# A change to a kernel

A Trainium2 kernel in Tile for eight cores. Each change is traced through the code before it is run; then its result is given, and at the end why.

## The inputs

From the reference program:

~~~python
D_MODEL = 2048
BATCH = 1
SEQ = 256
DEPTH = 1
GDN_HEADS = 8
GDN_HEAD_DIM = 128
GDN_WIDTH = GDN_HEADS * GDN_HEAD_DIM
CONV_WIDTH = 4
GDN_CHUNK = 64
MOBA_HEADS = 8
MOBA_HEAD_DIM = 128
MOBA_WIDTH = MOBA_HEADS * MOBA_HEAD_DIM
MOBA_BLOCK = 256
MOBA_TOPK = 3
MOBA_QCHUNK = 128
NORM_EPS = 1e-6
NEG_INF = -1e30
SPLITS = (3 * GDN_WIDTH, GDN_WIDTH, GDN_HEADS, GDN_HEADS, 3 * MOBA_WIDTH, MOBA_WIDTH, D_MODEL, D_MODEL)
IN_WIDTH = 3 * GDN_WIDTH + GDN_WIDTH + 2 * GDN_HEADS + 3 * MOBA_WIDTH + MOBA_WIDTH + 2 * D_MODEL
kernel_name = "hybrid_gdn_moba_gated_merge"
_drawn_inputs = setup_float32
def setup_float32(seed: int = 0) -> dict:
    key = jax.random.key(0)
    ks = jax.random.split(key, 12)
    f32 = jnp.float32
    x = jax.random.normal(ks[0], (BATCH, SEQ, D_MODEL), f32)
    pre_norm_w = 1.0 + 0.05 * jax.random.normal(ks[1], (DEPTH, D_MODEL), f32)
    w_in = jax.random.normal(ks[2], (DEPTH, D_MODEL, IN_WIDTH), f32) * (D_MODEL ** -0.5)
    conv_w = jax.random.normal(ks[3], (DEPTH, CONV_WIDTH, 3 * GDN_WIDTH), f32) * (CONV_WIDTH ** -0.5)
    a_log = jnp.log(jax.random.uniform(ks[4], (DEPTH, GDN_HEADS), f32, minval=1.0, maxval=16.0))
    dt = jnp.exp(jax.random.uniform(ks[5], (DEPTH, GDN_HEADS), f32, minval=np.log(1e-3), maxval=np.log(1e-1)))
    dt_bias = dt + jnp.log(-jnp.expm1(-dt))
    gdn_norm_w = 1.0 + 0.05 * jax.random.normal(ks[6], (DEPTH, GDN_HEAD_DIM), f32)
    w_branch_a = jax.random.normal(ks[7], (DEPTH, GDN_WIDTH, D_MODEL), f32) * (GDN_WIDTH ** -0.5)
    w_branch_b = jax.random.normal(ks[8], (DEPTH, MOBA_WIDTH, D_MODEL), f32) * (MOBA_WIDTH ** -0.5)
    w_out = jax.random.normal(ks[9], (DEPTH, D_MODEL, D_MODEL), f32) * (D_MODEL ** -0.5)
    post_norm_w = 1.0 + 0.05 * jax.random.normal(ks[10], (DEPTH, D_MODEL), f32)
    return {"x": x, "pre_norm_w": pre_norm_w, "w_in": w_in, "conv_w": conv_w, "a_log": a_log,
            "dt_bias": dt_bias, "gdn_norm_w": gdn_norm_w, "w_branch_a": w_branch_a,
            "w_branch_b": w_branch_b, "w_out": w_out, "post_norm_w": post_norm_w}
def setup_float32(seed=0):
    import zlib
    import numpy as np
    out = dict(_drawn_inputs(seed))
    spreads = {}
    factors = {}
    for name, (base, spread) in spreads.items():
        noise = np.random.default_rng([zlib.crc32(name.encode()), seed]).standard_normal(out[name].shape)
        drawn = base * np.exp(spread * noise) if base else spread * noise
        out[name] = __import__('jax').numpy.asarray(drawn.astype(out[name].dtype))
    for name, factor in factors.items():
        out[name] = (out[name] * factor).astype(out[name].dtype)
    return out
def setup_inputs():
    return {k: jnp.asarray(v).astype(jnp.bfloat16) for k, v in setup_float32(0).items()}
~~~

## The kernel

This version passes the check below.

~~~python
from concourse import mybir
import concourse.bass as bass
from concourse.libnrt import (
    TRN2_NUM_CORES_PER_NODE as NODE,
    PhysicalAddress,
    get_dma_mask_from_physical,
    logical_to_physical_core_id,
)
from concourse.kernels.custom_comms.operand import DstId, remote_transfer
ALU = mybir.AluOpType
ACTF = mybir.ActivationFunctionType
AX = mybir.AxisListType
BF = mybir.dt.bfloat16
F32 = mybir.dt.float32
F16 = mybir.dt.float16
SYNC = mybir.DependencyInfo(mybir.DependencyClass.Sync, mybir.DependencyReason.DATA)
NEG = -1e30
EPS = 1e-6
MESH = ("core_a", "core_b", "hbm")
def input_shard_spec():
    return {
        "w_branch_a": (None, None, MESH),
        "w_branch_b": (None, None, MESH),
        "w_out": (None, None, MESH),
        "post_norm_w": (None, MESH),
        "a_log": (None, MESH),
        "dt_bias": (None, MESH),
    }
def pair_plan(node_id_4):
    phys = [logical_to_physical_core_id(lg, node_id_4, trn_type="TRN2") for lg in range(NODE)]
    out = {}
    for lg, ps in enumerate(phys):
        taken, writes = 0, []
        for pd in phys[lg - lg % 2:lg - lg % 2 + 2]:
            free = get_dma_mask_from_physical(ps, pd) & ~taken
            mine = [e for e in range(16) if free >> e & 1][:8]
            assert len(mine) == 8
            m = sum(1 << e for e in mine)
            taken |= m
            writes.append((pd, m))
        out[ps] = (lg % 2, writes)
    return out
def root_plan(node_id_4):
    phys = [logical_to_physical_core_id(lg, node_id_4, trn_type="TRN2") for lg in range(NODE)]
    out = {}
    for lg, ps in enumerate(phys):
        pd = phys[lg - lg % 8]
        free = get_dma_mask_from_physical(ps, pd)
        mine = [e for e in range(16) if free >> e & 1][:8]
        assert len(mine) == 8
        out[ps] = (lg % 8, pd, sum(1 << e for e in mine))
    return out
def kernel(tc, ins, outs):
    nc = tc.nc
    x = ins["x"][0]
    w_in = ins["w_in"][0].rearrange("(k p) c -> p k c", p=128)
    groups = [list(range(8))]
    pairs = [pair_plan(i) for i in range(2)]
    roots = [root_plan(i) for i in range(2)]
    n_arms = NODE if pairs[0] == pairs[1] and roots[0] == roots[1] else 4 * NODE
    with tc.sbuf_pool(name="sb", bufs=1) as sb, tc.psum_pool(name="ps", bufs=1) as ps, tc.manual_schedule():
        mixer(tc, nc, ins, outs, x, w_in, groups, pairs, roots, n_arms, sb, ps)
def mixer(tc, nc, ins, outs, x, w_in, groups, pairs, roots, n_arms, sb, ps):
    def T(shape, dt, name, **kw):
        return sb.tile(shape, dt, name=name, **kw)
    BUFS = {"tr": 1, "pj": 3, "g": 4}
    def P(shape, tag, name, dt=F32):
        return ps.tile(shape, dt, name=name, tag=tag, bufs=BUFS[tag])
    flying = []
    def load(out, in_, depth=3, eng=nc.sync):
        d = eng.dma_start(out=out, in_=in_)
        if len(flying) >= depth:
            e = flying[-depth]
            tc.add_manual_dep(d.ins, e.ins.name, SYNC, reason="DMA turn")
        flying.append(d)
        return d
    nc.scalar.preload_act_table_set("natural_log_exp_and_others")
    prow = T([16, 128], BF, "prow")
    nc.scalar.dma_start(out=prow[:], in_=ins["pre_norm_w"][0].rearrange("(k p) -> k p", p=128))
    xt = T([128, 2, 2048], BF, "xt")
    xr = x.rearrange("(t p) d -> p t d", p=128)
    def load_x(c, eng):
        load(xt[:, :, c * 512:(c + 1) * 512], xr[:, :, c * 512:(c + 1) * 512], 8, eng)
    load_x(0, nc.sync)
    load_x(1, nc.sync)
    load_x(2, nc.sync)
    load_x(3, nc.sync)
    pid = nc.sync.partition_id()
    par = pid % 2
    pc0 = (pid // 2) * 256
    W = {}
    quarters = [(4 * q, 4) for q in range(4)]
    def load_w(name, col, parts, depth=3):
        if name not in W:
            W[name] = T([128, 16, 256], BF, name)
        for k, n in parts:
            load(W[name][:, k:k + n, :], w_in[:, k:k + n, bass.ds(col, 256)], depth)
    load_w("w1", pc0 + 1024 + par * 1024, ((0, 2), (2, 2), (4, 3), (7, 3), (10, 3), (13, 3)), 8)
    wba = T([128, 16, 16], BF, "wba")
    load(wba[:], w_in[:, :, 4096:4112], 8)
    sc2 = T([128, 2], BF, "sc2")
    nc.sync.dma_start(out=sc2[:, 0:1], in_=ins["a_log"][:, :].to_broadcast([128, 1]))
    nc.sync.dma_start(out=sc2[:, 1:2], in_=ins["dt_bias"][:, :].to_broadcast([128, 1]))
    load_w("w2", pc0 + par * 3072, quarters, 5)
    load_w("w3", pc0 + 4112 + par * 1024, quarters)
    load_w("w4", pc0 + 4112 + 2048 + par * 1024, quarters)
    load_w("wga", pid * 256 + 8208, quarters)
    wa = T([128, 8, 256], BF, "wa")
    war = ins["w_branch_a"][0].rearrange("(h p) c -> p h c", p=128)
    wb = T([128, 8, 256], BF, "wb")
    wbr = ins["w_branch_b"][0].rearrange("(h p) c -> p h c", p=128)
    load_w("wgb", pid * 256 + 8208 + 2048, quarters)
    for h in range(2):
        load(wa[:, 4 * h:4 * h + 4, :], war[:, 4 * h:4 * h + 4, :])
    for h in range(2):
        load(wb[:, 4 * h:4 * h + 4, :], wbr[:, 4 * h:4 * h + 4, :])
    wo = T([128, 16, 256], BF, "wo")
    wor = ins["w_out"][0].rearrange("(h p) c -> p h c", p=128)
    for h in range(4):
        load(wo[:, h * 4:(h + 1) * 4, :], wor[:, h * 4:(h + 1) * 4, :])
    pnw = T([128, 256], BF, "pnw")
    load(pnw[:], ins["post_norm_w"][:, :].to_broadcast([128, 256]))
    ones_b = T([128, 128], BF, "ones_b")
    nc.gpsimd.memset(ones_b[:], 1.0)
    identb = T([128, 128], BF, "identb")
    nc.gpsimd.affine_select(out=identb[:], in_=ones_b[:], pattern=[[-1, 128]], compare_op=ALU.is_equal,
                            fill=0.0, base=0, channel_multiplier=1)
    ones_f = T([128, 128], F32, "ones_f")
    nc.vector.memset(ones_f[:], 1.0)
    zb = T([128, 128], BF, "zb")
    nc.vector.memset(zb[:], 0.0)
    half_p = T([128, 2], F32, "half_p")
    nc.vector.memset(half_p[:], 0.5)
    half_n = T([128, 2], F32, "half_n")
    nc.vector.memset(half_n[:], -0.5)
    eps2 = T([128, 2], F32, "eps2")
    nc.vector.memset(eps2[:], EPS)
    rows = T([16, 128], BF, "rows")
    nc.vector.memset(rows[:], 0.0)
    rec = [T([128, 2, 260], BF, f"rec{i}") for i in range(4)]
    nc.vector.memset(rec[0][:, :, 0:4], 0.0)
    nc.vector.memset(rec[1][:, :, 0:4], 0.0)
    ev_a = T([128, 8, 256], BF, "ev_a")
    ev_b = T([128, 8, 256], BF, "ev_b")
    ev_m = T([128, 8, 256], BF, "ev_m")
    ev_n = [T([128, 8, 128], BF, f"ev_n{t}") for t in range(2)]
    ev_y = [T([128, 17, 65], F32, f"ev_y{c}") for c in range(2)]
    for e in ev_y:
        nc.vector.memset(e[:, 0:16, :], 0.0)
        nc.vector.memset(e[:, 16:17, :], 4 * EPS)
    pid_v = nc.vector.partition_id()
    warm = P([128, 128], "g", "warm")
    for i in range(19):
        nc.tensor.matmul(warm[:], lhsT=identb[:], rhs=identb[:], start=(i == 0), stop=(i == 18))
    pid_p = nc.gpsimd.partition_id()
    for s in (1, 2, 0):
        nc.gpsimd.dma_start(out=rows[4 * s:4 * s + 4, :],
                            in_=ins["conv_w"][0][:, bass.ds(pid_p * 128 + s * 1024, 128)])
    nc.gpsimd.dma_start(out=rows[12:13, :], in_=ins["gdn_norm_w"][:, :])
    cc_cm = tc.collective(replica_groups=groups, sems=13,
                          shared_outs=[r[:] for r in (*rec, ev_a, ev_b, ev_m, *ev_n, *ev_y)])
    cc = cc_cm.__enter__()
    tri_b = T([128, 128], BF, "tri_b")
    nc.gpsimd.affine_select(out=tri_b[:], in_=ones_b[:], pattern=[[1, 128]], compare_op=ALU.is_ge,
                            fill=0.0, base=0, channel_multiplier=-1)
    m_incl = T([128, 128], BF, "m_incl")
    nc.gpsimd.affine_select(out=m_incl[:], in_=zb[:], pattern=[[-1, 128]], compare_op=ALU.is_ge,
                            fill=NEG, base=0, channel_multiplier=1)
    tri_s = T([128, 128], F32, "tri_s")
    nc.gpsimd.affine_select(out=tri_s[:], in_=ones_f[:], pattern=[[1, 128]], compare_op=ALU.is_gt,
                            fill=0.0, base=0, channel_multiplier=-1)
    bd = T([128, 128], BF, "bd")
    bv = bd[:].rearrange("p (n b) -> p n b", b=16)
    nc.gpsimd.affine_select(out=bv, in_=ones_b[:].rearrange("p (n b) -> p n b", b=16), pattern=[[-16, 8], [0, 16]],
                            compare_op=ALU.is_ge, fill=0.0, base=0, channel_multiplier=1)
    nc.gpsimd.affine_select(out=bv, in_=bv, pattern=[[16, 8], [0, 16]],
                            compare_op=ALU.is_ge, fill=0.0, base=15, channel_multiplier=-1)
    bdc = T([128, 128], BF, "bdc")
    nc.gpsimd.tensor_tensor(bdc[:], ones_b[:], bd[:], ALU.subtract)
    identh = T([128, 128], F16, "identh")
    nc.gpsimd.tensor_copy(identh[:], identb[:])
    pcol = T([128, 16], F32, "pcol")
    ssx = T([128, 3, 2], F32, "ssx")
    junk = T([128, 1024], BF, "junk")
    hT = T([128, 16, 256], BF, "hT")
    def turn(c):
        pt = P([128, 4, 256], "g", f"pt{c}", BF)
        for k in range(4):
            for t in range(2):
                nc.tensor.transpose(pt[:, k, t * 128:(t + 1) * 128],
                                    xt[:, t, (4 * c + k) * 128:(4 * c + k + 1) * 128], identb[:])
        for k in range(4):
            nc.vector.tensor_scalar(hT[:, 4 * c + k, :], pt[:, k, :], pcol[:, 4 * c + k:4 * c + k + 1], None,
                                    op0=ALU.mult)
        if c != 2:
            c0 = min(c, 2)
            for t in range(2):
                nc.scalar.activation(junk[:, 0:(c + 1 - c0) * 512], xt[:, t, c0 * 512:(c + 1) * 512], ACTF.Square,
                                     scale=2048 ** -0.5, accum_out=ssx[:, c0, t:t + 1])
    first = {}
    def sec0(k0, n):
        for j in range(2):
            if j not in first:
                first[j] = P([128, 256], "pj", f"pp0{j}")
            for k in range(k0, k0 + n):
                nc.tensor.matmul(first[j][:], lhsT=W["w1"][:, k, j * 128:(j + 1) * 128], rhs=hT[:, k, :],
                                 start=(k == 0), stop=(k == 15))
    ps_r = P([128, 16], "pj", "ps_r", BF)
    nc.tensor.transpose(ps_r[:], prow[:], identb[0:16, 0:16])
    nc.vector.tensor_copy(pcol[:], ps_r[:])
    turn(0)
    turn(1)
    turn(2)
    turn(3)
    ms = T([128, 2], F32, "ms")
    ms0 = T([128, 2], F32, "ms0")
    nc.gpsimd.tensor_tensor(ms0[:], ssx[:, 0, :], eps2[:], ALU.add)
    ms1 = T([128, 2], F32, "ms1")
    nc.gpsimd.tensor_tensor(ms1[:], ssx[:, 1, :], ms0[:], ALU.add)
    rstd = T([128, 2], F32, "rstd")
    lnm = T([128, 2], F32, "lnm")
    for t in range(2):
        nc.scalar.activation(lnm[:, t:t + 1], ssx[:, 2, t:t + 1], ACTF.Ln, bias=ms1[:, t:t + 1])
    rhl = T([128, 2, 2], BF, "rhl")
    nc.scalar.activation(rhl[:, 0, :], lnm[:], ACTF.Exp, scale=-0.5)
    nc.scalar.activation(rstd[:], lnm[:], ACTF.Exp, scale=-0.5)
    nc.gpsimd.tensor_tensor(rhl[:, 1, :], rstd[:], rhl[:, 0, :], ALU.subtract)
    sec0(0, 2)
    sec0(2, 2)
    sec0(4, 3)
    sec0(7, 3)
    sec0(10, 3)
    ps_c = P([128, 16], "g", "ps_c", BF)
    nc.tensor.transpose(ps_c[:], rows[:], identb[0:16, 0:16])
    ccol = T([128, 16], F32, "ccol")
    nc.vector.tensor_copy(ccol[:], ps_c[:])
    hw = T([128, 1], F32, "hw")
    nc.vector.tensor_scalar(hw[:], ccol[:, 12:13], 0.5, None, op0=ALU.mult)
    ps_rb = P([128, 256], "g", "ps_rb")
    for t in range(2):
        for i in range(2):
            nc.tensor.matmul(ps_rb[:, t * 128:(t + 1) * 128], lhsT=rhl[:, i, t:t + 1].to_broadcast([128, 128]),
                             rhs=identb[:], start=(i == 0), stop=(i == 1))
    rbc = T([128, 256], F32, "rbc")
    nc.scalar.copy(rbc[:], ps_rb[:])
    sec0(13, 3)
    negA = T([128, 1], F32, "negA")
    nc.scalar.activation(negA[:], sc2[:, 0:1], ACTF.Exp)
    sec = [T([128, 2, 256], BF, f"sec{i}") for i in range(4)]
    def swap(i):
        for arm in tc.SwitchCoreId([mybir.EngineType.Pool], n=n_arms):
            me, writes = pairs[arm.node_id_4 & 1][arm.pa.phys]
            tr = []
            for j, (dst, mask) in enumerate(writes):
                pa = PhysicalAddress.from_phys(dst)
                tr.append(remote_transfer(dst_ids=[DstId(rid=pa.rid, pnc=pa.pnc)], dma_engine_mask=mask,
                                          remote_sem=cc.sems[i].sem, src=sec[i][:, j, :],
                                          dst=rec[i][:, me, 4:260]))
            cc.remote_dma_fused(tr)
        cc.wait_inc(cc.sems[i], 16, acquire=[rec[i][:]])
    def gather(i, dst, src):
        inc = cc.remote_dma_broadcast_einops(dst[:], src[:], remote_sem=cc.sems[i], repeat="R p f -> S p R f")
        cc.wait_inc(cc.sems[i], inc, acquire=[dst[:]])
    for j in range(2):
        nc.vector.tensor_tensor(sec[0][:, j, :], first[j][:], rbc[:], ALU.mult)
    swap(0)
    tga = T([128, 2, 256], F32, "tga")
    tgb = T([128, 2, 256], F32, "tgb")
    def stream():
        pq = [P([128, 256], "pj", f"pp1{j}") for j in range(2)]
        for k in range(16):
            for j in range(2):
                nc.tensor.matmul(pq[j][:], lhsT=W["w2"][:, k, j * 128:(j + 1) * 128], rhs=hT[:, k, :],
                                 start=(k == 0), stop=(k == 15))
                if k == 15:
                    raw = T([128, 256], F32, f"raw{j}")
                    nc.scalar.copy(raw[:], pq[j][:])
                    nc.gpsimd.tensor_tensor(sec[1][:, j, :], raw[:], rbc[:], ALU.mult)
                    if j == 1:
                        swap(1)
                yield 1
        for i, w in ((2, "w3"), (3, "w4")):
            for j in range(2):
                p = P([128, 256], "pj", f"pp{i}{j}")
                for k in range(16):
                    nc.tensor.matmul(p[:], lhsT=W[w][:, k, j * 128:(j + 1) * 128], rhs=hT[:, k, :],
                                     start=(k == 0), stop=(k == 15))
                    if k == 15:
                        nc.vector.tensor_tensor(sec[i][:, j, :], p[:], rbc[:], ALU.mult)
                        if j == 1:
                            swap(i)
                    yield 1
        for c in range(2):
            p = P([128, 256], "pj", f"pga{c}")
            for k in range(16):
                nc.tensor.matmul(p[:], lhsT=W["wga"][:, k, c * 128:(c + 1) * 128], rhs=hT[:, k, :],
                                 start=(k == 0), stop=(k == 15))
                if k == 15:
                    g = T([128, 256], F32, f"gga{c}")
                    nc.vector.tensor_tensor(g[:], p[:], rbc[:], ALU.mult)
                    nc.scalar.activation(tga[:, c, :], g[:], ACTF.Tanh, scale=0.5)
                yield 1
        for t, c in ((0, 0), (0, 1), (1, 0), (1, 1)):
            sl = slice(t * 128, (t + 1) * 128)
            if (t, c) != (0, 1):
                p = P([128, 2, 128], "pj", f"pgb{t}{c}")
            for k in range(16):
                nc.tensor.matmul(p[:, c, :], lhsT=W["wgb"][:, k, c * 128:(c + 1) * 128], rhs=hT[:, k, sl],
                                 start=(k == 0), stop=(k == 15))
                if k == 15 and (t, c) != (0, 0):
                    cs = slice(0, 2) if t == 0 else slice(c, c + 1)
                    n = cs.stop - cs.start
                    g = T([128, n, 128], F32, f"ggb{t}{c}")
                    nc.vector.tensor_tensor(g[:], p[:, cs, :], rbc[:, sl].unsqueeze(1).to_broadcast([128, n, 128]),
                                            ALU.mult)
                    nc.scalar.activation(tgb[:, cs, sl], g[:], ACTF.Tanh, scale=0.5)
                yield 0.5
    held = []
    left = stream()
    count = [0]
    def fill(n):
        goal = count[0] + n
        while count[0] < goal:
            done = next(left, 0)
            if not done:
                break
            count[0] += done
    def flush():
        while held:
            held.pop(0)()
    def fill_to(n):
        fill(n - count[0])
    def conv_pool(xp, s, name):
        r = None
        for j in range(4):
            m = T([128, 256], F32, f"cm{j}_{name}")
            nc.gpsimd.tensor_scalar(m[:], xp[:, 1 + j:257 + j], ccol[:, 4 * s + j:4 * s + j + 1], 1.0,
                                    op0=ALU.mult, op1=ALU.mult)
            if r is not None:
                a = T([128, 256], F32, f"ca{j}_{name}")
                nc.gpsimd.tensor_tensor(a[:], r[:], m[:], ALU.add)
                m = a
            r = m
        return r
    ps_ba = P([128, 2, 16], "g", "ps_ba")
    for t in range(2):
        for k in range(16):
            nc.tensor.matmul(ps_ba[:, t, :], lhsT=hT[:, k, t * 128:(t + 1) * 128], rhs=wba[:, k, :],
                             start=(k == 0), stop=(k == 15))
    dtb = T([128, 1], F32, "dtb")
    nc.vector.tensor_copy(dtb[:], sc2[:, 1:2])
    ba = T([128, 2, 16], F32, "ba")
    for t in range(2):
        nc.vector.tensor_scalar(ba[:, t, :], ps_ba[:, t, :], rstd[:, t:t + 1], None, op0=ALU.mult)
    zg = T([128, 2], F32, "zg")
    nc.vector.tensor_scalar(zg[:], ba[:, :, bass.ds(pid_v + 8, 1)], dtb[:], None, op0=ALU.add)
    pcv = conv_pool(rec[0][:, 1, :], 2, "v")
    ck = [T([128, 256], F32, f"ck{j}") for j in range(4)]
    def tap(j):
        xp = rec[0][:, 0, 1 + j:257 + j]
        if j == 0:
            nc.vector.tensor_scalar(ck[0][:], xp, ccol[:, 4:5], None, op0=ALU.mult)
        else:
            nc.vector.scalar_tensor_tensor(ck[j][:], xp, ccol[:, 4 + j:5 + j], ck[j - 1][:], op0=ALU.mult, op1=ALU.add)
    tap(0)
    zz = T([128, 4], F32, "zz")
    nc.vector.scalar_tensor_tensor(zz[:, 0:2], zg[:], -1.0, zg[:], op0=ALU.mult, op1=ALU.min)
    nc.vector.tensor_scalar(zz[:, 2:4], ba[:, :, bass.ds(pid_v, 1)].rearrange("p a b -> p (a b)"), -1.0, None,
                            op0=ALU.mult)
    zexp = T([128, 4], F32, "zexp")
    nc.scalar.activation(zexp[:], zz[:], ACTF.Exp)
    zln = T([128, 4], F32, "zln")
    nc.scalar.activation(zln[:], zexp[:], ACTF.Ln, bias=1.0)
    nc.scalar.preload_act_table_set("exp_and_others")
    tap(1)
    tap(2)
    zsp = T([128, 2], F32, "zsp")
    nc.vector.scalar_tensor_tensor(zsp[:], zg[:], 0.0, zln[:, 0:2], op0=ALU.max, op1=ALU.add)
    tap(3)
    gcol = T([128, 2], F32, "gcol")
    nc.vector.tensor_scalar(gcol[:], zsp[:], negA[:], -1.0, op0=ALU.mult, op1=ALU.mult)
    ghl = T([128, 2, 2], BF, "ghl")
    nc.vector.tensor_copy(ghl[:, 0, :], gcol[:])
    nc.vector.tensor_tensor(ghl[:, 1, :], gcol[:], ghl[:, 0, :], ALU.subtract)
    beta = T([128, 2], F32, "beta")
    def silu2(pc, name):
        th = T([128, 256], F32, f"th_{name}")
        nc.scalar.activation(th[:], pc[:], ACTF.Tanh, scale=0.5)
        o = T([128, 256], BF, f"cs_{name}")
        nc.vector.scalar_tensor_tensor(o[:], th[:], 1.0, pc[:], op0=ALU.add, op1=ALU.mult)
        return o
    kT = silu2(ck[3], "k")
    nc.scalar.activation(beta[:], zln[:, 2:4], ACTF.Exp, scale=-1.0)
    sqk = T([128, 256], BF, "sqk")
    nc.scalar.activation(sqk[:], kT[:], ACTF.Square)
    fill(30)
    ps_gc = P([128, 2], "g", "ps_gc")
    for i in range(2):
        nc.tensor.matmul(ps_gc[:], lhsT=tri_b[:], rhs=ghl[:, i, :], start=(i == 0), stop=(i == 1))
    gc = T([128, 2], F32, "gc")
    nc.vector.tensor_copy(gc[:], ps_gc[:])
    pd = P([128, 2, 128], "g", "pd")
    for t in range(2):
        for i in range(2):
            nc.tensor.matmul(pd[:, t, :], lhsT=ghl[:, i, t:t + 1].to_broadcast([128, 128]), rhs=tri_b[:],
                             start=(i == 0), stop=(i == 1))
    dm = T([128, 2, 128], F32, "dm")
    for t in range(2):
        nc.vector.tensor_scalar(dm[:, t, :], pd[:, t, :], gc[:, t:t + 1], 0.0, op0=ALU.subtract, op1=ALU.min)
    de = T([128, 2, 128], F32, "de")
    nc.scalar.activation(de[:], dm[:], ACTF.Exp)
    eg1 = T([128, 1], F32, "eg1")
    nc.scalar.activation(eg1[:], gc[:, 1:2], ACTF.Exp)
    egb = T([128, 128], F32, "egb")
    nc.scalar.activation(egb[:], pd[:, 1, :], ACTF.Exp)
    fill(6)
    ps_sk = P([128, 2], "g", "ps_sk")
    for t in range(2):
        nc.tensor.matmul(ps_sk[:, t:t + 1], lhsT=sqk[:, t * 128:(t + 1) * 128], rhs=ones_b[:, 0:1],
                         start=True, stop=True)
    ssk = T([128, 2], F32, "ssk")
    nc.vector.tensor_scalar(ssk[:], ps_sk[:], 4 * EPS, None, op0=ALU.add)
    rk2 = T([128, 2], F32, "rk2")
    nc.vector.reciprocal(rk2[:], ssk[:])
    cc_ = T([128, 2], F32, "cc_")
    nc.vector.tensor_tensor(cc_[:], rk2[:], beta[:], ALU.mult)
    dd = T([128, 2, 2, 128], F32, "dd")
    nc.vector.tensor_tensor(dd[:, :, 0, :], de[:], tri_s[:].unsqueeze(1).to_broadcast([128, 2, 128]), ALU.mult)
    nk = T([128, 2], F32, "nk")
    nc.gpsimd.tensor_tensor(nk[:], ssk[:], half_p[:], ALU.pow)
    LT = T([128, 2, 128], F16, "LT")
    pg = [P([128, 128], "g", f"pg{t}") for t in range(2)]
    for t in range(2):
        nc.tensor.matmul(pg[t][:], lhsT=kT[:, t * 128:(t + 1) * 128], rhs=kT[:, t * 128:(t + 1) * 128],
                         start=True, stop=True)
        nc.vector.scalar_tensor_tensor(LT[:, t, :], pg[t][:], cc_[:, t:t + 1], dd[:, t, 0, :],
                                       op0=ALU.mult, op1=ALU.mult)
    nc.gpsimd.tensor_tensor(dd[:, :, 1, :], de[:], tri_b[:].unsqueeze(1).to_broadcast([128, 2, 128]), ALU.mult)
    fill(12)
    def bc2(m):
        return m[:].unsqueeze(1).to_broadcast([128, 2, 128])
    pl = P([128, 2, 128], "tr", "pl", F16)
    for t in range(2):
        nc.tensor.transpose(pl[:, t, :], LT[:, t, :], identh[:])
        if t == 0:
            fill(1)
    p1T = T([128, 2, 128], F16, "p1T")
    nc.vector.tensor_tensor(p1T[:], LT[:], bc2(bd), ALU.mult)
    p1 = T([128, 2, 128], F16, "p1")
    nc.vector.tensor_tensor(p1[:], pl[:], bc2(bd), ALU.mult)
    flush()
    fill(6)
    tt0 = T([128, 2, 128], F16, "tt0")
    nN = T([128, 2, 128], F16, "nN")
    cur = [(p1[:, t, :], p1T[:, t, :]) for t in range(2)]
    tt = [tt0[:, t, :] for t in range(2)]
    rhs = [T([128, 128], BF, "rhs0"), T([128, 256], BF, "rhs1")]
    kd0 = T([128, 128], BF, "kd0")
    nkh = T([128, 2], F32, "nkh")
    def power(step):
        nxt = list(cur)
        if step < 3:
            n = 2 if step < 2 else 1
            for t in range(2):
                a, aT = cur[t]
                pp = P([128, 2, 128], "g", f"pw{step}{t}")
                nc.tensor.matmul(pp[:, 0, :], lhsT=aT, rhs=a, start=True, stop=True)
                if n == 2:
                    nc.tensor.matmul(pp[:, 1, :], lhsT=a, rhs=aT, start=True, stop=True)
                o = T([128, 2, 128], F16, f"po{step}{t}")
                nc.scalar.copy(o[:, 0:n, :], pp[:, 0:n, :])
                nxt[t] = (o[:, 0, :], o[:, 1, :])
        if step > 0:
            for t in range(2):
                pp = P([128, 128], "g", f"tw{step}{t}")
                nc.tensor.matmul(pp[:], lhsT=cur[t][0], rhs=tt[t], start=True, stop=True)
                o = T([128, 128], F16, f"to{step}{t}")
                nc.vector.tensor_tensor(o[:], pp[:], tt[t], ALU.add)
                tt[t] = o[:]
        cur[:] = nxt
    power(0)
    nc.vector.tensor_tensor(tt0[:], bc2(identh), p1T[:], ALU.subtract)
    nc.vector.tensor_tensor(nN[:], pl[:], bc2(bdc), ALU.mult)
    nc.vector.tensor_scalar(nkh[:], nk[:], 0.5, None, op0=ALU.mult)
    kcd = T([128, 1], F32, "kcd")
    nc.vector.tensor_tensor(kcd[:], de[:, 0, 127:128], cc_[:, 0:1], ALU.mult)
    def qx(j):
        return rec[1][:, 0, 1 + j:257 + j]
    cq = [T([128, 256], F32, f"cq{j}") for j in range(6)]
    for j in (2, 3):
        nc.gpsimd.tensor_scalar(cq[j][:], qx(j), ccol[:, j:j + 1], 1.0, op0=ALU.mult, op1=ALU.mult)
    nc.gpsimd.tensor_tensor(cq[4][:], cq[2][:], cq[3][:], ALU.add)
    th_v = T([128, 256], F32, "th_v")
    nc.scalar.activation(th_v[:], pcv[:], ACTF.Tanh, scale=0.5)
    fill(5)
    power(1)
    vT = T([128, 256], BF, "vT")
    nc.vector.scalar_tensor_tensor(vT[:], th_v[:], 1.0, pcv[:], op0=ALU.add, op1=ALU.mult)
    nc.vector.tensor_scalar(cq[0][:], qx(0), ccol[:, 0:1], None, op0=ALU.mult)
    pk = P([128, 2, 128], "tr", "pk", BF)
    for t in range(2):
        nc.tensor.transpose(pk[:, t, :], kT[:, t * 128:(t + 1) * 128], identb[:])
    nc.scalar.activation(kd0[:], pk[:, 0, :], ACTF.Copy, scale=kcd[:])
    nc.scalar.activation(rhs[1][:, 128:256], pk[:, 1, :], ACTF.Copy, scale=eg1[:])
    fill(4)
    power(2)
    nc.vector.scalar_tensor_tensor(cq[1][:], qx(1), ccol[:, 1:2], cq[0][:], op0=ALU.mult, op1=ALU.add)
    fill(2)
    pv = P([128, 2, 128], "tr", "pv", BF)
    for t in range(2):
        nc.tensor.transpose(pv[:, t, :], vT[:, t * 128:(t + 1) * 128], identb[:])
    for t in range(2):
        nc.scalar.activation(rhs[t][:, 0:128], pv[:, t, :], ACTF.Copy, scale=nkh[:, t:t + 1])
    fill(4)
    power(3)
    pcq = cq[5]
    nc.vector.tensor_tensor(pcq[:], cq[1][:], cq[4][:], ALU.add)
    fill(5)
    xs, ys = [], []
    for t in range(2):
        px = P([128, 2, 128], "g", f"px{t}")
        nc.tensor.matmul(px[:, 0, :], lhsT=tt[t], rhs=nN[:, t, :], start=True, stop=True)
        nc.tensor.matmul(px[:, 1, :], lhsT=nN[:, t, :], rhs=tt[t], start=True, stop=True)
        xn = T([128, 2, 128], F16, f"xn{t}")
        nc.scalar.activation(xn[:], px[:], ACTF.Copy, scale=-1.0)
        xs.append(xn)
    for t in range(2):
        n = 128 * (t + 1)
        py0 = P([128, n], "g", f"py0{t}")
        nc.tensor.matmul(py0[:], lhsT=tt[t], rhs=rhs[t][:], start=True, stop=True)
        y0 = T([128, n], BF, f"y0{t}")
        nc.scalar.copy(y0[:], py0[:])
        ys.append(y0)
    def apply(name, t, mT, y):
        n = 128 * (t + 1)
        p = P([128, n], "g", f"pa_{name}{t}")
        nc.tensor.matmul(p[:], lhsT=mT, rhs=y[:], start=True, stop=True)
        o = T([128, n], BF, f"{name}{t}")
        nc.vector.tensor_tensor(o[:], p[:], y[:], ALU.add)
        return o
    fill(3)
    x2 = []
    for t in range(2):
        xn = xs[t]
        p2 = P([128, 2, 128], "g", f"p2{t}")
        nc.tensor.matmul(p2[:, 0, :], lhsT=xn[:, 1, :], rhs=xn[:, 0, :], start=True, stop=True)
        nc.tensor.matmul(p2[:, 1, :], lhsT=xn[:, 0, :], rhs=xn[:, 1, :], start=True, stop=True)
        o = T([128, 2, 128], F16, f"x2{t}")
        nc.scalar.copy(o[:], p2[:])
        x2.append(o)
    for t in range(2):
        ys[t] = apply("y1", t, xs[t][:, 1, :], ys[t])
        if t == 0:
            fill(1)
    qT = silu2(pcq, "q")
    sqq = T([128, 256], BF, "sqq")
    nc.scalar.activation(sqq[:], qT[:], ACTF.Square)
    fill(2)
    x4 = []
    for t in range(2):
        p4 = P([128, 128], "g", f"p4{t}")
        nc.tensor.matmul(p4[:], lhsT=x2[t][:, 0, :], rhs=x2[t][:, 1, :], start=True, stop=True)
        o = T([128, 128], F16, f"x4{t}")
        nc.scalar.copy(o[:], p4[:])
        x4.append(o)
        if t == 0:
            fill(0)
    fill(0)
    for t in range(2):
        ys[t] = apply("y2", t, x2[t][:, 1, :], ys[t])
        if t == 0:
            fill(1)
    qg1 = T([128, 128], F32, "qg1")
    nc.gpsimd.tensor_tensor(qg1[:], qT[:, 128:256], egb[:], ALU.mult)
    zc = rec[1][:, 1, 4:260]
    tz = T([128, 256], F32, "tz")
    nc.scalar.activation(tz[:], zc, ACTF.Tanh, scale=0.5)
    zw = T([128, 256], F32, "zw")
    nc.scalar.activation(zw[:], zc, ACTF.Copy, scale=hw[:])
    gzb = T([128, 256], BF, "gzb")
    nc.vector.scalar_tensor_tensor(gzb[:], tz[:], 1.0, zw[:], op0=ALU.add, op1=ALU.mult)
    fill(7)
    us = []
    for t in range(2):
        n = 128 * (t + 1)
        p = P([128, n], "g", f"pa_u{t}")
        nc.tensor.matmul(p[:], lhsT=x4[t][:], rhs=ys[t][:], start=True, stop=True)
        o = T([128, n], BF, f"uu{t}")
        nc.vector.tensor_tensor(o[:], p[:], ys[t][:], ALU.add)
        us.append(o)
        if t == 0:
            fill(1)
    u0, uw1 = us
    AT = T([128, 2, 128], BF, "AT")
    for t in range(2):
        pa = P([128, 128], "g", f"pa{t}")
        nc.tensor.matmul(pa[:], lhsT=kT[:, t * 128:(t + 1) * 128], rhs=qT[:, t * 128:(t + 1) * 128],
                         start=True, stop=True)
        nc.vector.scalar_tensor_tensor(AT[:, t, :], pa[:], cc_[:, t:t + 1], dd[:, t, 1, :],
                                       op0=ALU.mult, op1=ALU.mult)
    ps_sq = P([128, 2], "tr", "ps_sq")
    for t in range(2):
        nc.tensor.matmul(ps_sq[:, t:t + 1], lhsT=sqq[:, t * 128:(t + 1) * 128], rhs=ones_b[:, 0:1],
                         start=True, stop=True)
    eq = T([128, 2], F32, "eq")
    nc.vector.tensor_scalar(eq[:], ps_sq[:], 4 * EPS, EPS * 128, op0=ALU.add, op1=ALU.mult)
    fill(8)
    pS = P([128, 128], "g", "pS")
    nc.tensor.matmul(pS[:], lhsT=kd0[:], rhs=u0[:], start=True, stop=True)
    S1 = T([128, 128], BF, "S1")
    nc.scalar.copy(S1[:], pS[:])
    ss_o = T([128, 2], F32, "ss_o")
    fill(4)
    po = [P([128, 128], "g", f"po_{t}") for t in range(2)]
    nc.tensor.matmul(po[0][:], lhsT=AT[:, 0, :], rhs=u0[:], start=True, stop=True)
    nc.scalar.activation(junk[:, 0:128], po[0][:], ACTF.Square, accum_out=ss_o[:, 0:1])
    fill(0)
    pm = P([128, 128], "g", "pm")
    nc.tensor.matmul(pm[:], lhsT=uw1[:, 128:256], rhs=AT[:, 1, :], start=True, stop=True)
    pT1 = T([128, 128], BF, "pT1")
    nc.vector.tensor_tensor(pT1[:], qg1[:], pm[:], ALU.subtract)
    fill(5)
    nc.tensor.matmul(po[1][:], lhsT=AT[:, 1, :], rhs=uw1[:, 0:128], start=True, stop=False)
    nc.tensor.matmul(po[1][:], lhsT=pT1[:], rhs=S1[:], start=False, stop=True)
    nc.scalar.activation(junk[:, 0:128], po[1][:], ACTF.Square, accum_out=ss_o[:, 1:2])
    mo_ = T([128, 2], F32, "mo_")
    nc.vector.scalar_tensor_tensor(mo_[:], ss_o[:], 1.0 / 128, eq[:], op0=ALU.mult, op1=ALU.add)
    ro = T([128, 2], F32, "ro")
    nc.gpsimd.tensor_tensor(ro[:], mo_[:], half_n[:], ALU.pow)
    fill(0)
    mq = rec[2][:, 0, 4:260]
    mk = rec[2][:, 1, 4:260]
    scale = 128 ** -0.5
    pqs = []
    for t in range(2):
        n = 128 * (t + 1)
        pq = P([128, n], "g", f"pq{t}")
        for c in range(t + 1):
            nc.tensor.matmul(pq[:, c * 128:(c + 1) * 128], lhsT=mq[:, t * 128:(t + 1) * 128],
                             rhs=mk[:, c * 128:(c + 1) * 128], start=True, stop=(c < t))
        nc.tensor.matmul(pq[:, t * 128:n], lhsT=identb[:], rhs=m_incl[:], start=False, stop=True)
        pqs.append(pq)
    pr = []
    for t in range(2):
        n = 128 * (t + 1)
        pq = pqs[t]
        mx = T([128, 1], F32, f"mx{t}")
        nc.vector.reduce_max(mx[:], pq[:], axis=AX.X)
        nmx = T([128, 1], F32, f"nmx{t}")
        nc.vector.tensor_scalar(nmx[:], mx[:], -scale, None, op0=ALU.mult)
        pe = T([128, n], F32, f"pe{t}")
        sm = T([128, 1], F32, f"sm{t}")
        nc.scalar.activation(pe[:], pq[:], ACTF.Exp, bias=nmx[:], scale=scale, accum_out=sm[:])
        pr.append((pe, sm))
    fill_to(96)
    mz = rec[3][:, 1, 4:260]
    tmz = T([128, 256], F32, "tmz")
    nc.scalar.activation(tmz[:], mz, ACTF.Tanh, scale=0.5)
    oa = T([128, 2, 128], BF, "oa")
    for t in range(2):
        nc.vector.tensor_scalar(oa[:, t, :], po[t][:], ro[:, t:t + 1], None, op0=ALU.mult)
    pbs = []
    for t in range(2):
        pe, sm = pr[t]
        rs = T([128, 1], F32, f"rs{t}")
        nc.vector.reciprocal(rs[:], sm[:])
        pb = T([128, 128 * (t + 1)], BF, f"pb{t}")
        pbs.append((pb, pe, rs))
    nc.vector.tensor_scalar(pbs[0][0][:], pbs[0][1][:], pbs[0][2][:], None, op0=ALU.mult)
    fill(12)
    poT = P([128, 256], "tr", "poT", BF)
    for t in range(2):
        nc.tensor.transpose(poT[:, t * 128:(t + 1) * 128], oa[:, t, :], identb[:])
    oaT = T([128, 256], BF, "oaT")
    nc.vector.tensor_tensor(oaT[:], poT[:], gzb[:], ALU.mult)
    gather(5, ev_a, oaT)
    nc.vector.tensor_scalar(pbs[1][0][:], pbs[1][1][:], pbs[1][2][:], None, op0=ALU.mult)
    pbs = [p[0] for p in pbs]
    tmz2 = T([128, 256], F32, "tmz2")
    nc.vector.tensor_scalar(tmz2[:], tmz[:], 0.5, 0.5, op0=ALU.mult, op1=ALU.add)
    sz = T([128, 256], F32, "sz")
    nc.gpsimd.tensor_tensor(sz[:], tmz2[:], mz, ALU.mult)
    mv = T([128, 2, 128], BF, "mv")
    fill(5)
    pmv = P([128, 2, 128], "g", "pmv", BF)
    for t in range(2):
        nc.tensor.transpose(pmv[:, t, :], rec[3][:, 0, 4 + t * 128:132 + t * 128], identb[:])
    nc.scalar.copy(mv[:], pmv[:])
    fill(0)
    ppt = P([128, 3, 128], "tr", "ppt", BF)
    nc.tensor.transpose(ppt[:, 0, :], pbs[0][:], identb[:])
    nc.tensor.transpose(ppt[:, 1, :], pbs[1][:, 0:128], identb[:])
    nc.tensor.transpose(ppt[:, 2, :], pbs[1][:, 128:256], identb[:])
    pts = T([128, 3, 128], BF, "pts")
    nc.scalar.copy(pts[:], ppt[:])
    fill(6)
    pob = P([128, 256], "g", "pob")
    nc.tensor.matmul(pob[:, 0:128], lhsT=mv[:, 0, :], rhs=pts[:, 0, :], start=True, stop=True)
    nc.tensor.matmul(pob[:, 128:256], lhsT=mv[:, 0, :], rhs=pts[:, 1, :], start=True, stop=False)
    nc.tensor.matmul(pob[:, 128:256], lhsT=mv[:, 1, :], rhs=pts[:, 2, :], start=False, stop=True)
    obT = T([128, 256], BF, "obT")
    nc.vector.tensor_tensor(obT[:], pob[:], sz[:], ALU.mult)
    gather(4, ev_b, obT)
    fill_to(144)
    fa = T([128, 2, 256], F32, "fa")
    def branch_a(t):
        sl = slice(t * 128, (t + 1) * 128)
        pa_ = P([128, 2, 128], "g", f"pua{t}")
        for c in range(2):
            for h in range(8):
                nc.tensor.matmul(pa_[:, c, :], lhsT=wa[:, h, c * 128:(c + 1) * 128], rhs=ev_a[:, h, sl],
                                 start=(h == 0), stop=(h == 7))
        nc.vector.scalar_tensor_tensor(fa[:, :, sl], tga[:, :, sl], 1.0, pa_[:], op0=ALU.add, op1=ALU.mult)
    def merge(slot, dst, t, cs):
        sl = slice(t * 128, (t + 1) * 128)
        n = cs.stop - cs.start
        pb_ = P([128, n, 128], "g", f"pub{slot}")
        for c in range(n):
            for h in range(8):
                nc.tensor.matmul(pb_[:, c, :], lhsT=wb[:, h, (cs.start + c) * 128:(cs.start + c + 1) * 128],
                                 rhs=ev_b[:, h, sl], start=(h == 0), stop=(h == 7))
        f = T([128, n, 128], F32, f"fb{slot}")
        nc.vector.scalar_tensor_tensor(f[:], tgb[:, cs, sl], 1.0, pb_[:], op0=ALU.add, op1=ALU.mult)
        mT = T([128, n * 128], BF, f"mT{slot}")
        nc.vector.tensor_tensor(mT[:].rearrange("p (c i) -> p c i", c=n), fa[:, cs, sl], f[:], ALU.add)
        gather(slot, dst, mT)
    branch_a(0)
    fill_to(147)
    merge(6, ev_m, 0, slice(0, 2))
    branch_a(1)
    fill_to(152)
    merge(7, ev_n[0], 1, slice(0, 1))
    fill_to(160)
    merge(10, ev_n[1], 1, slice(1, 2))
    nc.scalar.preload_act_table_set("sqrt_and_others")
    yb = [T([128, 2, 65], F32, f"yb{t}") for t in range(2)]
    def out_mm(p, t, c, cols):
        for r in range(8):
            m = ev_m[:, r, c * 128:(c + 1) * 128] if t == 0 else ev_n[c][:, r, :]
            nc.tensor.matmul(p[:], lhsT=m, rhs=wo[:, 2 * r + c, cols],
                             start=(c == 0 and r == 0), stop=(c == 1 and r == 7))
    def out_part(p, t, h):
        nc.scalar.activation(junk[:, h * 128:(h + 1) * 128], p[:], ACTF.Square, scale=2048 ** -0.5,
                             accum_out=yb[t][:, h, 64:65])
        nc.vector.tensor_tensor(yb[t][:, h, 0:64].bitcast(BF), p[:], pnw[:, h * 128:(h + 1) * 128], ALU.mult)
    def send(t):
        for arm in tc.SwitchCoreId([mybir.EngineType.Pool], n=n_arms):
            me, dst, mask = roots[arm.node_id_4 & 1][arm.pa.phys]
            pa = PhysicalAddress.from_phys(dst)
            for h in range(2):
                sem = cc.sems[(8, 9, 11, 12)[2 * t + h]]
                cc.remote_dma_fused([remote_transfer(
                    dst_ids=[DstId(rid=pa.rid, pnc=pa.pnc)], dma_engine_mask=mask, remote_sem=sem.sem,
                    src=yb[t][:, h:h + 1, :], dst=ev_y[t][:, 2 * me + h:2 * me + h + 1, :])])
                if me == 0:
                    cc.wait_inc(sem, 64, acquire=[ev_y[t][:]])
    def sum_y(t):
        sy = T([128, 1], F32, f"sy{t}")
        nc.vector.tensor_reduce(sy[:], ev_y[t][:, :, 64:65].rearrange("p a b -> p (a b)"),
                                axis=AX.X, op=ALU.add)
        return sy
    for t in range(2):
        for h in range(2):
            p = P([128, 128], "g", f"py{t}{h}")
            for c in range(2):
                out_mm(p, t, c, slice(h * 128, (h + 1) * 128))
            if (t, h) == (1, 1):
                sy0 = sum_y(0)
            out_part(p, t, h)
        send(t)
    out_r = outs[0][0].rearrange("(t p) d -> p t d", p=128)
    pf = {}
    PE_COLS = {(0, 2): 512, (0, 3): 512, (1, 2): 512, (1, 3): 256}
    for t in range(2):
        for c in (2, 3):
            pf[t, c] = P([128, 512], "pj" if (t, c) == (1, 3) else "g" if c == 2 or t == 1 else "tr", f"pf{t}{c}")
            n = PE_COLS[t, c]
            nc.tensor.matmul(pf[t, c][:, 0:n], lhsT=identb[:], rhs=xt[:, t, c * 512:c * 512 + n],
                             start=True, stop=False)
    ry = [T([128, 1], F32, f"ry{t}") for t in range(2)]
    dgy = [T([128, 128], BF, f"dgy{t}") for t in range(2)]
    ot = [T([128, 2048], BF, f"ot{t}") for t in range(2)]
    def root_y(t, sy):
        qy = T([128, 1], F32, f"qy{t}")
        nc.scalar.activation(qy[:], sy[:], ACTF.Sqrt)
        nc.vector.reciprocal(ry[t][:], qy[:])
        nc.vector.tensor_scalar(dgy[t][:], identb[:], ry[t][:], None, op0=ALU.mult)
    def split(ap):
        return ap.rearrange("p (a b) -> p a b", b=128)
    def y_of(t, c0, n):
        return ev_y[t][:, c0 // 128:(c0 + n) // 128, 0:64].bitcast(BF)
    def by_dve(t, c0, n):
        nc.vector.scalar_tensor_tensor(split(ot[t][:, c0:c0 + n]), y_of(t, c0, n), ry[t][:],
                                       split(xt[:, t, c0:c0 + n]), op0=ALU.mult, op1=ALU.add)
    def by_pool(t, c0, n):
        tmp = T([128, n], F32, f"tmp{t}{c0}")
        nc.gpsimd.tensor_scalar(split(tmp[:]), y_of(t, c0, n), ry[t][:], 1.0, op0=ALU.mult, op1=ALU.mult)
        nc.gpsimd.tensor_tensor(ot[t][:, c0:c0 + n], tmp[:], xt[:, t, c0:c0 + n], ALU.add)
    def pe_part(t, c):
        n = PE_COLS[t, c]
        nc.tensor.matmul(split(pf[t, c][:, 0:n]), lhsT=dgy[t][:], rhs=y_of(t, c * 512, n), start=False, stop=True)
    def act_part(t, c):
        n = PE_COLS[t, c]
        nc.scalar.copy(ot[t][:, c * 512:c * 512 + n], pf[t, c][:, 0:n])
    def store(t, c, n=1, eng=nc.sync):
        eng.dma_start(out=out_r[:, t, c * 512:(c + n) * 512], in_=ot[t][:, c * 512:(c + n) * 512])
    root_y(0, sy0)
    pe_part(0, 2)
    pe_part(0, 3)
    by_dve(0, 0, 512)
    by_pool(0, 768, 256)
    store(0, 0)
    by_dve(0, 512, 256)
    act_part(0, 2)
    store(0, 1)
    store(0, 2)
    sy1 = sum_y(1)
    root_y(1, sy1)
    act_part(0, 3)
    store(0, 3)
    by_pool(1, 1792, 256)
    pe_part(1, 2)
    pe_part(1, 3)
    by_dve(1, 0, 512)
    act_part(1, 2)
    store(1, 0)
    store(1, 2)
    act_part(1, 3)
    by_dve(1, 512, 512)
    store(1, 1)
    store(1, 3)
    cc_cm.__exit__(None, None, None)
~~~

## The check

Each version is built for the chip and then run in the instruction-level simulator with its race detector on. The run must end, and the outputs must be finite and agree with the reference within bounds. A version can fail by a data race, a semaphore race, a deadlock, NaN or inf, wrong values, a read of memory that it has not written, or a refusal by the build. The simulator fills memory that was never written with NaN and refuses most reads of bytes that still belong to an earlier tile. Tile gives a tile its slot at its first write; tiles of one tag take their slots in the order in which the code first writes them, while other ready work may be reordered; a deadlock over slots is found when the kernel is built.

## Change 1, to the kernel above

~~~diff
--- before.py
+++ after.py
@@ -144,10 +144,10 @@
     ev_b = T([128, 8, 256], BF, "ev_b")
     ev_m = T([128, 8, 256], BF, "ev_m")
     ev_n = [T([128, 8, 128], BF, f"ev_n{t}") for t in range(2)]
-    ev_y = [T([128, 17, 65], F32, f"ev_y{c}") for c in range(2)]
+    ev_y = [T([128, 9, 130], F32, f"ev_y{c}") for c in range(2)]
     for e in ev_y:
-        nc.vector.memset(e[:, 0:16, :], 0.0)
-        nc.vector.memset(e[:, 16:17, :], 4 * EPS)
+        nc.vector.memset(e[:, 0:8, :], 0.0)
+        nc.vector.memset(e[:, 8:9, :], 2 * EPS)
     pid_v = nc.vector.partition_id()
     warm = P([128, 128], "g", "warm")
     for i in range(19):
@@ -212,7 +212,6 @@
     turn(1)
     turn(2)
     turn(3)
-    ms = T([128, 2], F32, "ms")
     ms0 = T([128, 2], F32, "ms0")
     nc.gpsimd.tensor_tensor(ms0[:], ssx[:, 0, :], eps2[:], ALU.add)
     ms1 = T([128, 2], F32, "ms1")
@@ -733,16 +732,19 @@
     fill_to(160)
     merge(10, ev_n[1], 1, slice(1, 2))
     nc.scalar.preload_act_table_set("sqrt_and_others")
-    yb = [T([128, 2, 65], F32, f"yb{t}") for t in range(2)]
+    yb = [T([128, 130], F32, f"yb{t}") for t in range(2)]
+    HALF = [((0, 128), (128, 256)), ((0, 192), (192, 256))]
+    PART = [((0, 65), (65, 130)), ((0, 97), (97, 130))]
     def out_mm(p, t, c, cols):
         for r in range(8):
             m = ev_m[:, r, c * 128:(c + 1) * 128] if t == 0 else ev_n[c][:, r, :]
             nc.tensor.matmul(p[:], lhsT=m, rhs=wo[:, 2 * r + c, cols],
                              start=(c == 0 and r == 0), stop=(c == 1 and r == 7))
     def out_part(p, t, h):
-        nc.scalar.activation(junk[:, h * 128:(h + 1) * 128], p[:], ACTF.Square, scale=2048 ** -0.5,
-                             accum_out=yb[t][:, h, 64:65])
-        nc.vector.tensor_tensor(yb[t][:, h, 0:64].bitcast(BF), p[:], pnw[:, h * 128:(h + 1) * 128], ALU.mult)
+        a, b = HALF[t][h]
+        nc.scalar.activation(junk[:, a:b], p[:], ACTF.Square, scale=2048 ** -0.5,
+                             accum_out=yb[t][:, 129 * h:129 * h + 1])
+        nc.vector.tensor_tensor(yb[t][:, 1 + a // 2:1 + b // 2].bitcast(BF), p[:], pnw[:, a:b], ALU.mult)
     def send(t):
         for arm in tc.SwitchCoreId([mybir.EngineType.Pool], n=n_arms):
             me, dst, mask = roots[arm.node_id_4 & 1][arm.pa.phys]
@@ -751,19 +753,19 @@
                 sem = cc.sems[(8, 9, 11, 12)[2 * t + h]]
                 cc.remote_dma_fused([remote_transfer(
                     dst_ids=[DstId(rid=pa.rid, pnc=pa.pnc)], dma_engine_mask=mask, remote_sem=sem.sem,
-                    src=yb[t][:, h:h + 1, :], dst=ev_y[t][:, 2 * me + h:2 * me + h + 1, :])])
+                    src=yb[t][:, slice(*PART[t][h])], dst=ev_y[t][:, me, slice(*PART[t][h])])])
                 if me == 0:
                     cc.wait_inc(sem, 64, acquire=[ev_y[t][:]])
     def sum_y(t):
         sy = T([128, 1], F32, f"sy{t}")
-        nc.vector.tensor_reduce(sy[:], ev_y[t][:, :, 64:65].rearrange("p a b -> p (a b)"),
-                                axis=AX.X, op=ALU.add)
+        nc.vector.tensor_reduce(sy[:], ev_y[t][:, :, 0:130:129], axis=AX.XY, op=ALU.add)
         return sy
     for t in range(2):
         for h in range(2):
-            p = P([128, 128], "g", f"py{t}{h}")
+            cols = slice(*HALF[t][h])
+            p = P([128, cols.stop - cols.start], "g", f"py{t}{h}")
             for c in range(2):
-                out_mm(p, t, c, slice(h * 128, (h + 1) * 128))
+                out_mm(p, t, c, cols)
             if (t, h) == (1, 1):
                 sy0 = sum_y(0)
             out_part(p, t, h)
@@ -786,9 +788,9 @@
         nc.vector.reciprocal(ry[t][:], qy[:])
         nc.vector.tensor_scalar(dgy[t][:], identb[:], ry[t][:], None, op0=ALU.mult)
     def split(ap):
-        return ap.rearrange("p (a b) -> p a b", b=128)
+        return ap.rearrange("p (a b) -> p a b", b=256)
     def y_of(t, c0, n):
-        return ev_y[t][:, c0 // 128:(c0 + n) // 128, 0:64].bitcast(BF)
+        return ev_y[t][:, c0 // 256:(c0 + n) // 256, 1:129].bitcast(BF)
     def by_dve(t, c0, n):
         nc.vector.scalar_tensor_tensor(split(ot[t][:, c0:c0 + n]), y_of(t, c0, n), ry[t][:],
                                        split(xt[:, t, c0:c0 + n]), op0=ALU.mult, op1=ALU.add)
~~~

### Trace

1. Hunks in order.
 - `ev_y` becomes two F32 tiles [128, 9, 130], zero in slots 0..7 and `2 * EPS` in slot 8.
 - The tile `ms` is dropped.
 - `yb` becomes [128, 130]. `HALF` gives the column ranges of each half and `PART` the word ranges sent. `out_part` writes the sum at word `129 * h` and the products from word `1 + a // 2`.
 - `send` uses 2-D slices of `yb` and of `ev_y[t][:, me, ...]`. Semaphores 8, 9, 11, 12 and the count 64 stay.
 - `sum_y` reduces `ev_y[t][:, :, 0:130:129]` over `AX.XY`.
 - The `py` tiles (tag "g") take the width of `HALF`: 128, 128, 192, 64.
 - `split` uses b=256 and `y_of` uses slots of 256 columns, words 1:129.

2. `ms`: is the name read anywhere? The code reads `ms0` and `ms1`, written by the two Pool additions, and `lnm` takes `ms1` as its bias. Nothing else names `ms`. Its removal takes no written bytes away.

3. Space. Each `ev_y` goes from 17·65·4 = 4420 to 9·130·4 = 4680 bytes per partition, so the two grow by 520 bytes before padding. `yb` stays at 520 bytes each. The big tiles (six weights of 8192, `wo`, `xt`, `hT`, `wa`/`wb`, the `ev_*` and `ot`) make about 104 KiB plus the two `ev_y`. The many 1 KiB temporaries add perhaps 50 to 60 KiB. The growth is small against the roughly 208 KiB usable, so it is likely harmless.

4. Packing in `yb`, all four trips.
 - (0,0): a,b = 0,128. Sum at word 0, products in 1:65, which is 64 words = 128 bf16. `p` is [128,128] and `pnw[:, 0:128]` matches. Sent: 0:65.
 - (0,1): a,b = 128,256. Sum at word 129, products in 65:129. Sent: 65:130.
 - (1,0): a,b = 0,192. Sum at 0, products in 1:97, 96 words = 192 bf16. Sent: 0:97.
 - (1,1): a,b = 192,256. Sum at 129, products in 97:129, 32 words = 64 bf16. Sent: 97:130.
 Every word 0..129 is written before it is sent, because `send(t)` stands after both `out_part` calls of that t and names the same tile. No NaN word can travel. ScalarE's accumulator word and VectorE's words touch but do not overlap.

5. Operand legality in `out_part`. The SBUF destination starts at word 1, 65 or 97, a multiple of 4 bytes, so bf16 alignment holds. VectorE has one PSUM input, `p[:]`, and one SBUF input. `junk[:, a:b]` ends at 256 of 1024. Legal.

6. PSUM of `out_mm`. The widest output is 192 fp32 = 768 bytes, under one 2 KiB bank. `wo[:, 2 * r + c, cols]` has 128, 192 or 64 columns, equal to `p`. The first matmul has start at c=0, r=0, the last has stop at c=1, r=7, and the loop calls `out_mm` twice per `p`, so one group of 16 runs. Tag "g" still gets four `py` tiles in the same order, followed by the `pf` tiles in the same order. Each is released by the Square and the product in `out_part`. Slot order does not change, so no new cycle arises.

7. The remote writes. Source [128, 65] and destination `ev_y[t][:, me, 0:65]` [128, 65] are equal in shape, and likewise 97 and 33 words for t=1. `swap` in this kernel already hands `remote_transfer` a 2-D slice with an integer middle index, `rec[i][:, me, 4:260]`. Do senders overlap at the root? Rank 0 covers words 0..129, rank 3 covers 390..519, rank 7 covers 910..1039. Slot 8 starts at 1040 and receives nothing. The halves inside a slot meet at 65 or 97 without overlap.

8. Semaphore counts. Each sender uses a mask of 8 engines, and 8 senders give 8·8 = 64 per semaphore, the constant of `wait_inc(sem, 64, ...)`. Could the new size alter the increment? The DMA page of the Trainium skill has the semaphore count engines, not bytes. The mask is unchanged. For t=1, semaphores 11 and 12 remain one per half, so a larger first half cannot fill the second wait.

9. Does the memset race with an arriving half? The memsets precede `tc.collective(...)`, which lists `*ev_y` in `shared_outs`. Slots 0..7 are the ones overwritten, as the old 0..15 were, and the acquire names `ev_y[t][:]`, the whole tile. Readers come after the acquires: `sum_y(0)` sits in trip (1,1) after `send(0)`, and `sum_y(1)` after `send(1)`.

10. `sum_y`. Slice 0:130:129 selects words 0 and 129, shape [128, 9, 2] with steps 130 and 129. These steps do not merge, so a two-axis reduce is needed. Are the values right? Slots 0..7 give sixteen partial sums of squares/2048. Slot 8 gives 2·EPS twice, which is 4·EPS, the former single constant. The free axes lie inside the partition, where VectorE can reduce. Output is fp32 [128, 1], holding one value per partition. Whether the builder's shape check takes [128, 1] for an XY reduce of a 3-D operand is not printed, but one output element per partition agrees with the reduction. On cores other than the root the sum is 4·EPS, still positive for Sqrt.

11. `y_of` on every call.
 - `by_dve(0,0,512)`: slots 0:2.
 - `by_pool(0,768,256)`: slot 3.
 - `by_dve(0,512,256)`: slot 2.
 - `pe_part(0,2)`: 1024, n=512, slots 4:6; `pe_part(0,3)`: 1536, slots 6:8.
 - `pe_part(1,2)`: slots 4:6; `pe_part(1,3)`: 1536, n=256, slot 6.
 - `by_pool(1,1792,256)`: slot 7.
 - `by_dve(1,0,512)`: 0:2; `by_dve(1,512,512)`: 2:4.
 All starts and lengths are multiples of 256, so no integer division truncates. Slot r, words 1:129, bf16 view, is rank r's 256 output columns in order, since `HALF` packed 0..255 contiguously, and rank r owns columns 256r.. of `w_out`.

12. Shapes after the view: [128, n/256, 256] on both sides. `split` gives the same for `ot`, `xt`, `tmp` and `pf`. The moving operand in `pe_part` has 512 columns at most, with row step 260 bf16, and its output stays in one bank. Does the bitcast fall on whole words? 128 words become 256 bf16 from word offset 1, bf16 offset 2; steps of 130 words become 260. Sound.

13. Neighbours. `sum_y(0)` on VectorE keeps its place between the (1,1) matmuls and `out_part(1,1)`. No instruction is added and no wait removed.

14. Weighing. No fault was found. The riskiest new access is the strided two-axis read in `sum_y`. Its bytes are closed by `accum_out=yb[t][:, 129 * h:129 * h + 1]`, the `PART` slices and the memsets of slots 0..7 and of slot 8. The remaining doubt is the builder's acceptance of that reduce shape. The forecast is that the version passes.

Verdict before the run: it passes the check (chance of passing: 90 in 100).

### Result

The version passed the check.

## Why change 1 passed

A near version read memory that it had not written, or went out of bounds:

~~~text
concourse.bass_interp.WorkerFailure: Worker process crashed during simulation: 1 (exit code 1), 3 (exit code 1), 4 (exit code 1), 5 (exit code 1)
Worker 1 raised RuntimeError: Attempt to read data for sbuf tensor yb0_3142 (id: 190) accessed memory that's partially uninitialized
(The other workers' errors are in this exception's `raised`, and on stderr.)
~~~

From that version to this one (the hunks that bear on the fault; 3 others are left out):

~~~diff
--- before.py
+++ after.py
@@ -734,6 +733,7 @@
     merge(10, ev_n[1], 1, slice(1, 2))
     nc.scalar.preload_act_table_set("sqrt_and_others")
-    yb = [T([128, 2, 65], F32, f"yb{t}") for t in range(2)]
-    tst = [T([128, 2], F32, f"tst{t}") for t in range(2)]
+    yb = [T([128, 130], F32, f"yb{t}") for t in range(2)]
+    HALF = [((0, 128), (128, 256)), ((0, 192), (192, 256))]
+    PART = [((0, 65), (65, 130)), ((0, 97), (97, 130))]
     def out_mm(p, t, c, cols):
         for r in range(8):
@@ -742,7 +742,8 @@
                              start=(c == 0 and r == 0), stop=(c == 1 and r == 7))
     def out_part(p, t, h):
-        nc.scalar.activation(junk[:, h * 128:(h + 1) * 128], p[:], ACTF.Square, scale=2048 ** -0.5,
-                             accum_out=tst[t][:, h:h + 1])
-        nc.vector.tensor_tensor(yb[t][:, h, 0:64].bitcast(BF), p[:], pnw[:, h * 128:(h + 1) * 128], ALU.mult)
+        a, b = HALF[t][h]
+        nc.scalar.activation(junk[:, a:b], p[:], ACTF.Square, scale=2048 ** -0.5,
+                             accum_out=yb[t][:, 129 * h:129 * h + 1])
+        nc.vector.tensor_tensor(yb[t][:, 1 + a // 2:1 + b // 2].bitcast(BF), p[:], pnw[:, a:b], ALU.mult)
     def send(t):
         for arm in tc.SwitchCoreId([mybir.EngineType.Pool], n=n_arms):
@@ -753,17 +754,17 @@
                 cc.remote_dma_fused([remote_transfer(
                     dst_ids=[DstId(rid=pa.rid, pnc=pa.pnc)], dma_engine_mask=mask, remote_sem=sem.sem,
-                    src=yb[t][:, h:h + 1, :], dst=ev_y[t][:, 2 * me + h:2 * me + h + 1, :])])
+                    src=yb[t][:, slice(*PART[t][h])], dst=ev_y[t][:, me, slice(*PART[t][h])])])
                 if me == 0:
                     cc.wait_inc(sem, 64, acquire=[ev_y[t][:]])
     def sum_y(t):
         sy = T([128, 1], F32, f"sy{t}")
-        nc.vector.tensor_reduce(sy[:], ev_y[t][:, :, 64:65].rearrange("p a b -> p (a b)"),
-                                axis=AX.X, op=ALU.add)
+        nc.vector.tensor_reduce(sy[:], ev_y[t][:, :, 0:130:129], axis=AX.XY, op=ALU.add)
         return sy
     for t in range(2):
         for h in range(2):
-            p = P([128, 128], "g", f"py{t}{h}")
+            cols = slice(*HALF[t][h])
+            p = P([128, cols.stop - cols.start], "g", f"py{t}{h}")
             for c in range(2):
-                out_mm(p, t, c, slice(h * 128, (h + 1) * 128))
+                out_mm(p, t, c, cols)
             if (t, h) == (1, 1):
                 sy0 = sum_y(0)
~~~

The easiest place to break was word coverage in `yb`: `send` now ships word ranges given by `PART`, and each is exactly the words of one `HALF` column range plus a sum word at one end. The rule here, from the message, is that such a send's read of a tile's unwritten bytes is refused.

What holds it is the pair in `out_part`: `accum_out=yb[t][:, 129 * h:129 * h + 1]` writes words 0 and 129, and `yb[t][:, 1 + a // 2:1 + b // 2].bitcast(BF)` writes 1:65 and 65:129 for t=0, 1:97 and 97:129 for t=1. The sends 0:65, 65:130, 0:97, 97:130 therefore read only written words.

The near version shows the failure. Its `accum_out=tst[t][:, h:h + 1]` put the sums in another tile, while `src=yb[t][:, h:h + 1, :]` still sent all 65 words of each half. Word 64 of each half had no writer, and the message names `yb0` as "partially uninitialized". It does not name the instruction; in the printed lines only `send(0)` reads that tile.

At the root, `0:130:129` reads those same two words of each slot, and slot 8 gives 2·`2 * EPS`, the old `4 * EPS`.

On a chip. No chip run of this version is shown, and a pass in the simulator leaves that open.

The trace in hindsight. The forecast was right. Step 4 decided it, by listing written and sent words for all four trips; step 10 tied the reduce to the same words. Step 6 is inexact in one place: of the `pf` tiles only `pf02` and `pf12` carry tag "g", while `pf03` has "tr" and `pf13` has "pj". The change alters neither their tags nor their order, so the step's conclusion stands. On recount the other steps hold. The pass settles the doubt left open in steps 10 and 14, that the builder takes the `AX.XY` reduce into [128, 1]. Step 3's sum of the large tiles recounts to 104 KiB; its "perhaps 50 to 60 KiB" is an estimate, and the pass shows only that space sufficed.

To carry over. When a packed send buffer is re-laid out, list for every trip the words written, the value and its appended sum alike, against the words sent and the words the receiver reads.
